# A change to a kernel

A Trainium2 kernel in Tile. Each change is traced through the code before it is run; then its result is given, and at the end why.

## The inputs

From the reference program:

~~~python
D_MODEL = 1024
BATCH = 1
SEQ = 512
DEPTH = 2
DEC_BATCH = 1
DEC_SEQ = 512
PAST_LEN = 128
N_MIXERS = 2
N_FGROUPS = 8
F_GROUP = D_MODEL // N_FGROUPS
HEAD_DIM = 128
N_HEADS = D_MODEL // HEAD_DIM
N_KV_HEADS = 2
KV_GROUP = N_HEADS // N_KV_HEADS
QKV_DIM = (N_HEADS + 2 * N_KV_HEADS) * HEAD_DIM
AXIS_DIM = HEAD_DIM // 2
ROPE_THETA = 10000.0
GRID_W = 64
Q_BLOCK = 128
D_FF = 4 * D_MODEL
EPS = 1e-6
kernel_name = "fourier_gqa_axial_hybrid_encoder"
_drawn_inputs = setup_inputs
def setup_inputs(seed: int = 0) -> dict:
    key = jax.random.key(seed)
    ks = jax.random.split(key, 16)
    n_a = (DEPTH + N_MIXERS - 1) // N_MIXERS
    n_b = DEPTH // N_MIXERS
    f32 = jnp.float32
    def w(k, shape, fan_in):
        return jax.random.normal(k, shape, f32) * (fan_in ** -0.5)
    def gain(k, shape):
        return 1.0 + 0.02 * jax.random.normal(k, shape, f32)
    return {
        "x_prompt": jax.random.normal(ks[0], (BATCH, SEQ, D_MODEL), f32),
        "x_sample": jax.random.normal(ks[1], (DEC_BATCH, DEC_SEQ, D_MODEL), f32),
        "fourier_norm": gain(ks[2], (n_a, D_MODEL)),
        "fourier_w_out": w(ks[3], (n_a, D_MODEL, D_MODEL), D_MODEL),
        "attn_norm": gain(ks[4], (n_b, D_MODEL)),
        "attn_w_qkv": w(ks[5], (n_b, D_MODEL, QKV_DIM), D_MODEL),
        "attn_q_norm": gain(ks[6], (n_b, HEAD_DIM)),
        "attn_k_norm": gain(ks[7], (n_b, HEAD_DIM)),
        "attn_w_o": w(ks[8], (n_b, N_HEADS * HEAD_DIM, D_MODEL), N_HEADS * HEAD_DIM),
        "mlp_norm": gain(ks[9], (DEPTH, D_MODEL)),
        "mlp_w_up": w(ks[10], (DEPTH, D_MODEL, D_FF), D_MODEL),
        "mlp_w_down": w(ks[11], (DEPTH, D_FF, D_MODEL), D_FF),
        "final_norm": gain(ks[12], (D_MODEL,)),
    }
def setup_inputs(seed=0):
    import zlib
    import numpy as np
    out = dict(_drawn_inputs(seed))
    spreads = {}
    factors = {'fourier_norm': 4.252,
     'attn_norm': 8.0,
     'attn_q_norm': 8.0,
     'attn_k_norm': 8.0,
     'final_norm': 2.895}
    for name, (base, spread) in spreads.items():
        noise = np.random.default_rng([zlib.crc32(name.encode()), seed]).standard_normal(out[name].shape)
        drawn = base * np.exp(spread * noise) if base else spread * noise
        out[name] = __import__('jax').numpy.asarray(drawn.astype(out[name].dtype))
    for name, factor in factors.items():
        out[name] = (out[name] * factor).astype(out[name].dtype)
    return out
~~~

## The kernel

This version passes the check below.

~~~python
import math
from contextlib import ExitStack
import numpy as np
import concourse.bass as bass
import concourse.tile as tile
from concourse import mybir
from concourse._compat import with_exitstack
from concourse.masks import make_identity
F32 = mybir.dt.float32
F32R = mybir.dt.float32r
BF16 = mybir.dt.bfloat16
AF = mybir.ActivationFunctionType
ALU = mybir.AluOpType
AX = mybir.AxisListType
P = 128
D = 1024
S = 512
NSEQ = 2
NT = S // P
KC = D // P
DFF = 4096
NF = DFF // P
NH = 8
NKV = 2
HD = 128
EPS = 1e-6
GRID_W = 64
ROPE_THETA = 10000.0
FG = 2
@with_exitstack
def trunk_kernel(ctx, tc, x_in, y_out, dcos, dsin, feat, rope, gfour, gcol, grow, gfin,
                 w_four, w_nyq, w_qkv, w_o, w_up, w_down):
    nc = tc.nc
    ctx.enter_context(nc.allow_low_precision(reason="operands split into float32r halves"))
    cons = ctx.enter_context(tc.tile_pool(name="cons", bufs=1))
    rawp = ctx.enter_context(tc.tile_pool(name="rawp", bufs=3))
    wp = ctx.enter_context(tc.tile_pool(name="wp", bufs=6))
    act = ctx.enter_context(tc.tile_pool(name="act", bufs=32))
    tmp = ctx.enter_context(tc.tile_pool(name="tmp", bufs=7))
    sm = ctx.enter_context(tc.tile_pool(name="sm", bufs=24))
    psp = ctx.enter_context(tc.tile_pool(name="psp", bufs=8, space=bass.MemoryType.PSUM))
    drm = ctx.enter_context(tc.tile_pool(name="drm", bufs=1, space=bass.MemoryType.DRAM))
    n_ = [0]
    def nm(s):
        n_[0] += 1
        return f"{s}_{n_[0]}"
    def slot(shape, dt):
        return act.tile(shape, dt, tag="u4", name=nm("u"))
    def tm(shape=(P, 512), dt=F32):
        return tmp.tile(list(shape), dt, tag="t2", name=nm("t"))
    def small(n=4):
        return sm.tile([P, n], F32, tag="s", name=nm("s"), padded_shape=[P, 8])
    def ps():
        return psp.tile([P, 512], F32, tag="ps", name=nm("ps"))
    def f32(ap):
        return ap.bitcast(F32)
    def mm3(out, lh, ll, rh, rl, first, last):
        nc.tensor.matmul(out, lh, rh, start=first, stop=False)
        nc.tensor.matmul(out, lh, rl, start=False, stop=False)
        nc.tensor.matmul(out, ll, rh, start=False, stop=last)
    def split(dst_hi, dst_lo, src):
        nc.scalar.copy(dst_hi, src)
        nc.vector.tensor_sub(dst_lo, src, f32(dst_hi))
    def split_scaled(dst_hi, dst_lo, src, scale):
        nc.scalar.activation(dst_hi, src, AF.Copy, scale=scale)
        nc.vector.scalar_tensor_tensor(dst_lo, src, scale, f32(dst_hi), ALU.mult, ALU.subtract)
    def load_w(src):
        raw = rawp.tile([P, 1024], F32, tag="raw", name=nm("raw"))
        nc.sync.dma_start(raw, src)
        w = wp.tile([P, 2, 1024], F32R, tag="w", name=nm("w"))
        split(w[:, 0], w[:, 1], raw)
        return w
    def sumsq(xt, out):
        junk = tm((P, 1024), BF16)
        nc.scalar.activation(junk, xt, AF.Square, accum_out=out)
    def rsqrt(out, ss, n, inv):
        v, s, t = small(n), small(n), small(n)
        nc.vector.tensor_scalar(v[:, :n], ss, inv, EPS, ALU.mult, ALU.add)
        nc.scalar.activation(s[:, :n], v[:, :n], AF.Sqrt)
        r = small(n)
        nc.vector.reciprocal(r[:, :n], s[:, :n])
        nc.vector.tensor_mul(t[:, :n], r[:, :n], r[:, :n])
        nc.vector.tensor_mul(t[:, :n], t[:, :n], v[:, :n])
        nc.vector.tensor_scalar(t[:, :n], t[:, :n], -0.5, 1.5, ALU.mult, ALU.add)
        nc.vector.tensor_mul(out, r[:, :n], t[:, :n])
    xa = {}
    def load_x(q, t):
        xa[q, t] = slot([P, D], F32)
        nc.sync.dma_start(xa[q, t], x_in[q][t * P : (t + 1) * P, :])
    def table(src, n):
        raw = rawp.tile([P, n], F32, tag="raw", name=nm("raw"))
        nc.sync.dma_start(raw, src)
        return raw
    gr = slot([P, D], F32)
    nc.sync.dma_start(gr, gfour.to_broadcast([P, D]))
    for t in range(2):
        load_x(0, t)
    raw = table(dcos, 3 * 258)
    tabs = [slot([P, D], F32R) for _ in range(2)]
    cosT = [t[:, :516].rearrange("p (a b) -> p a b", a=2) for t in tabs]
    for c in range(2):
        split(cosT[c][:, 0], cosT[c][:, 1], raw[:, c * 258 : (c + 1) * 258])
    altT = tabs[0][0:1, 516:774]
    nc.scalar.copy(altT, raw[0:1, 516:774])
    for t in range(2, NT):
        load_x(0, t)
    raw = table(dsin, 512)
    sinT = slot([P, 2, 512], F32R)
    split(sinT[:, 0], sinT[:, 1], raw)
    raw = table(feat, 846)
    fslot = slot([P, D], F32R)
    ft = fslot[:, :512].rearrange("p (a b) -> p a b", a=2)
    split(ft[:, 0], ft[:, 1], raw[:, :256])
    nyqT = fslot[0:8, 512:1024]
    nc.scalar.copy(nyqT, raw[0:8, 334:846])
    pickT = tabs[1][:, 516:594]
    nc.scalar.copy(pickT, raw[:, 256:334])
    gc = cons.tile([P, 3 * KC], F32, name="gc")
    nc.sync.dma_start(gc, gcol)
    for t in range(NT):
        load_x(1, t)
    ident = cons.tile([P, P], F32, name="ident")
    make_identity(nc, ident)
    mask = cons.tile([P, 1], F32, name="mask")
    nc.vector.memset(mask, 1.0)
    nc.vector.memset(mask[0:1, :], 0.0)
    ee, oo, ny = {}, {}, {}
    def front(q, c):
        ss, r = small(2), small(2)
        pm = []
        for i in range(2):
            xt = xa[q, 2 * c + i]
            sumsq(xt, ss[:, i : i + 1])
            xg = slot([P, D], F32)
            (nc.gpsimd if i else nc.vector).tensor_mul(xg, xt, gr)
            p, m = tm(), tm()
            nc.vector.tensor_add(p, xg[:, :512], xg[:, 512:])
            nc.vector.tensor_sub(m, xg[:, :512], xg[:, 512:])
            pm.append((p, m))
        rsqrt(r[:, :2], ss[:, :2], 2, 1.0 / D)
        (p1, m1), (p2, m2) = pm
        nc.scalar.activation(p1, p1, AF.Copy, scale=r[:, 0:1])
        nc.scalar.activation(m1, m1, AF.Copy, scale=r[:, 0:1])
        n32 = sm.tile([P, 16], F32, tag="n32", name=nm("n32"), bufs=2)
        n = sm.tile([P, 2, 16], F32R, tag="ny", name=nm("ny"), bufs=4)
        for k, op in ((0, ALU.add), (1, ALU.subtract)):
            nc.vector.scalar_tensor_tensor(n32[:, 8 * k : 8 * k + 8], m2[:, 0:512:64], r[:, 1:2],
                                           m1[:, 0:512:64], ALU.mult, op)
        split(n[:, 0], n[:, 1], n32)
        nc.vector.scalar_tensor_tensor(m2, m2, r[:, 1:2], m1, ALU.mult, ALU.subtract)
        if c == 0:
            nc.vector.scalar_tensor_tensor(m2[0:1, :], p2[0:1, :], r[0:1, 1:2], p1[0:1, :],
                                           ALU.mult, ALU.subtract)
        nc.vector.scalar_tensor_tensor(p2, p2, r[:, 1:2], p1, ALU.mult, ALU.add)
        e, o = slot([P, 2, 512], F32R), slot([P, 2, 512], F32R)
        split(e[:, 0], e[:, 1], p2)
        split(o[:, 0], o[:, 1], m2)
        ee[q, c], oo[q, c], ny[q, c] = e, o, n
    def seq_even(o, lh0, lh1, alt):
        for c in range(2):
            mm3(o, lh0[c], lh1[c], cosT[c][:, 0], cosT[c][:, 1], c == 0, False)
        nc.tensor.matmul(o, alt[0], altT, start=False, stop=False)
        nc.tensor.matmul(o, alt[1], altT, start=False, stop=True)
    def seq_nyq(q):
        o = ps()
        seq_even(o[0:8, :258], [ny[q, c][:, 0, 0:8] for c in range(2)],
                 [ny[q, c][:, 1, 0:8] for c in range(2)],
                 [ny[q, 0][0:1, i, 8:16] for i in range(2)])
        an = slot([P, 2, 258], F32R)
        split(an[0:8, 0], an[0:8, 1], o[0:8, :258])
        return an
    def seq_stage(q, j):
        js = slice(j * P, (j + 1) * P)
        o, v = ps(), ps()
        seq_even(o[:, :258], [ee[q, c][:, 0, js] for c in range(2)],
                 [ee[q, c][:, 1, js] for c in range(2)],
                 [oo[q, 0][0:1, i, js] for i in range(2)])
        for c in range(2):
            cs = slice(c * 256, (c + 1) * 256)
            mm3(v[:, :256], oo[q, c][:, 0, js], oo[q, c][:, 1, js],
                sinT[:, 0, cs], sinT[:, 1, cs], c == 0, c == 1)
        a, b = slot([P, 2, 258], F32R), tm((P, 2, 256), F32R)
        split(a[:, 0], a[:, 1], o[:, :258])
        split(b[:, 0], b[:, 1], v[:, :256])
        return a, b
    u256 = cons.tile([P, 4, 2, 34], F32R, name="u256")
    nc.gpsimd.memset(f32(u256), 0.0)
    n256 = cons.tile([72, 34], F32R, name="n256")
    nc.gpsimd.memset(f32(n256), 0.0)
    uv, un = {}, {}
    def feat_stage(q, j, a, b, an, en):
        u, v = ps(), ps()
        mm3(u[:, :258], ft[:, 0, 0:P], ft[:, 1, 0:P], a[:, 0], a[:, 1], True, False)
        nyt = nyqT[:, j * P : (j + 1) * P]
        nc.tensor.matmul(u[:, :258], nyt, an[0:8, 0], start=False, stop=False)
        nc.tensor.matmul(u[:, :258], nyt, an[0:8, 1], start=False, stop=True)
        mm3(v[:, :256], ft[:, 0, P:], ft[:, 1, P:], b[:, 0], b[:, 1], True, True)
        ent = pickT[:, 6 - 2 * j : 78 - 2 * j]
        nc.tensor.matmul(en[0:72, :258], ent, a[:, 0], start=j == 0, stop=False)
        nc.tensor.matmul(en[0:72, :258], ent, a[:, 1], start=False, stop=j == 3)
        t = slot([P, 2, 512], F32R)
        split(t[:, 0, 0:256], t[:, 1, 0:256], u[:, :256])
        split(u256[:, j, 0, 32 * q : 32 * q + 1], u256[:, j, 1, 32 * q : 32 * q + 1], u[:, 256:257])
        split(t[:, 0, 256:], t[:, 1, 256:], v[:, :256])
        uv[q, j] = t
    def nyq_out(q, en):
        t = slot([P, 256], F32R)
        for d, src in ((t[0:72], en[0:72, :256]), (n256[:, 32 * q : 32 * q + 1], en[0:72, 256:257])):
            nc.scalar.copy(d, src)
            nc.vector.tensor_sub(d[64:72], src[64:72], f32(d[64:72]))
        un[q] = t
    for q in range(NSEQ):
        for c in range(2):
            front(q, c)
    for q in range(NSEQ):
        an, en, prev = seq_nyq(q), ps(), None
        for j in range(4):
            ab = seq_stage(q, j)
            if prev is not None:
                feat_stage(q, j - 1, *prev, an, en)
            prev = ab
        feat_stage(q, 3, *prev, an, en)
        nyq_out(q, en)
    def load_fold(j, op):
        ra = rawp.tile([P, 1024], F32, tag="raw", name=nm("raw"))
        rb = rawp.tile([P, 1024], F32, tag="raw", name=nm("raw"))
        nc.sync.dma_start(ra, w_four[0, j])
        nc.sync.dma_start(rb, w_four[1, j])
        nc.gpsimd.tensor_tensor(ra, ra, rb, op)
        return ra
    def product(o, lhs, ws, extra=None):
        for k in range(4):
            (lh, ll), (wh, wl) = lhs[k], ws[k]
            a, b = k == 0, k == 3 and extra is None
            for l, w, first, last in ((lh, wh, a, False), (lh, wl, False, False), (ll, wh, False, b)):
                for i in range(2):
                    nc.tensor.matmul(o[i], l, w[:, i * 512 : (i + 1) * 512], start=first, stop=last)
        if extra is not None:
            for i in range(2):
                nc.tensor.matmul(o[i], extra[0], extra[1][:, i * 512 : (i + 1) * 512],
                                 start=False, stop=True)
    we, wo = [], []
    for j in range(4):
        ra = load_fold(j, ALU.add)
        w = wp.tile([P, 2, 1024], F32R, tag="w", name=nm("w"))
        split(w[:, 0], w[:, 1], ra)
        we.append((w[:, 0], w[:, 1]))
    ra = rawp.tile([P, 1024], F32, tag="raw", name=nm("raw"))
    rb = rawp.tile([P, 1024], F32, tag="raw", name=nm("raw"))
    nc.sync.dma_start(ra[0:72], w_nyq[0])
    nc.sync.dma_start(rb[0:72], w_nyq[1])
    nc.gpsimd.tensor_sub(ra[0:72], ra[0:72], rb[0:72])
    wn = wp.tile([P, 2, 1024], F32R, tag="w", name=nm("w"))[0:72, 0]
    nc.scalar.copy(wn, ra[0:72])
    nc.vector.tensor_sub(wn[32:64], ra[32:64], f32(wn[32:64]))
    for j in range(4):
        ra = load_fold(j, ALU.subtract)
        wh, wl = slot([P, 1024], F32R), slot([P, 1024], F32R)
        split(wh, wl, ra)
        wo.append((wh, wl))
    for q in range(NSEQ):
        for i in range(2):
            o = (ps(), ps())
            ns = slice(i * P, (i + 1) * P)
            product(o, [(uv[q, k][:, 0, ns], uv[q, k][:, 1, ns]) for k in range(4)], we,
                    (un[q][0:72, ns], wn))
            xe, xo = xa[q, 2 * i], xa[q, 2 * i + 1]
            for h in range(2):
                sl = slice(h * 512, (h + 1) * 512)
                nc.vector.tensor_add(xe[:, sl], o[h], xe[:, sl])
                if i == 0:
                    nc.vector.scalar_tensor_tensor(xo[:, sl], o[h], mask, xo[:, sl],
                                                   ALU.mult, ALU.add)
                else:
                    nc.vector.tensor_add(xo[:, sl], o[h], xo[:, sl])
    o = (ps(), ps())
    product((o[0][0:34], o[1][0:34]), [(u256[:, k, 0], u256[:, k, 1]) for k in range(4)], we, (n256, wn))
    for q in range(NSEQ):
        for h in range(2):
            sl = slice(h * 512, (h + 1) * 512)
            nc.vector.tensor_add(xa[q, 1][0:1, sl], o[h][32 * q : 32 * q + 1, :], xa[q, 1][0:1, sl])
    for q in range(NSEQ):
        for i in range(2):
            o = (ps(), ps())
            ns = slice(256 + i * P, 256 + (i + 1) * P)
            product(o, [(uv[q, k][:, 0, ns], uv[q, k][:, 1, ns]) for k in range(4)], wo)
            xe, xo = xa[q, 2 * i], xa[q, 2 * i + 1]
            for h in range(2):
                sl = slice(h * 512, (h + 1) * 512)
                nc.vector.tensor_add(xe[:, sl], o[h], xe[:, sl])
                nc.vector.tensor_sub(xo[:, sl], xo[:, sl], o[h])
    def proj_acc(parts, ws, cols):
        o = (ps(), ps())
        n = len(parts)
        for k in range(n):
            hi, lo = parts[k][:, 0, cols], parts[k][:, 1, cols]
            w = ws[k]
            a, b = k == 0, k == n - 1
            nc.tensor.matmul(o[0], hi, w[:, 0, 0:512], start=a, stop=False)
            nc.tensor.matmul(o[1], hi, w[:, 0, 512:1024], start=a, stop=False)
            nc.tensor.matmul(o[0], hi, w[:, 1, 0:512], start=False, stop=False)
            nc.tensor.matmul(o[1], hi, w[:, 1, 512:1024], start=False, stop=False)
            nc.tensor.matmul(o[0], lo, w[:, 0, 0:512], start=False, stop=b)
            nc.tensor.matmul(o[1], lo, w[:, 0, 512:1024], start=False, stop=b)
        return o
    def out_proj(src, w_ap, q, t, kh, ws):
        o = proj_acc([src[q, 4 * kh + k] for k in range(4)], ws, slice(t * P, (t + 1) * P))
        for i in range(2):
            sl = slice(i * 512, (i + 1) * 512)
            nc.vector.tensor_add(xa[q, t][:, sl], o[i], xa[q, t][:, sl])
    def make_hT(q, g0):
        tiles = []
        for k in range(KC):
            pt = ps()
            for t in range(NT):
                nc.tensor.transpose(pt[:, t * P : (t + 1) * P],
                                    xa[q, t][:, k * P : (k + 1) * P], ident)
            h = slot([P, 2, 512], F32R)
            split_scaled(h[:, 0], h[:, 1], pt, gc[:, g0 + k : g0 + k + 1])
            tiles.append(h)
        return tiles
    def stats(q):
        ss = small(NT)
        for t in range(NT):
            sumsq(xa[q, t], ss[:, t : t + 1])
        return ss
    def rms2(q):
        ss, v, r = stats(q), small(NT), sm.tile([P, NT], F32, tag="r2", name=nm("r2"), bufs=4)
        nc.vector.tensor_scalar(v[:, :NT], ss[:, :NT], 1.0 / D, EPS, ALU.mult, ALU.add)
        nc.vector.reciprocal(r, v[:, :NT])
        return r
    def mlp(l, hT, r2):
        def up(fc):
            w = load_w(w_up[l, fc])
            o = (ps(), ps())
            for k in range(KC):
                wh, wl = w[:, 0, k * P : (k + 1) * P], w[:, 1, k * P : (k + 1) * P]
                a, b = k == 0, k == KC - 1
                for q in range(NSEQ):
                    nc.tensor.matmul(o[q], wh, hT[q][k][:, 0], start=a, stop=False)
                    nc.tensor.matmul(o[q], wh, hT[q][k][:, 1], start=False, stop=False)
                for q in range(NSEQ):
                    nc.tensor.matmul(o[q], wl, hT[q][k][:, 0], start=False, stop=b)
            res = []
            for q in range(NSEQ):
                r, a = tm(), tm()
                nc.scalar.activation(r, o[q], AF.Relu)
                nc.vector.tensor_mul(a, r, r)
                t = slot([P, 2, 512], F32R)
                split(t[:, 0], t[:, 1], a)
                res.append(t)
            return res
        def down(g, ats, last):
            ws = [load_w(w_down[l, g * FG + i]) for i in range(FG)]
            for q in range(NSEQ):
                for t in range(NT):
                    o = proj_acc([ats[i][q] for i in range(FG)], ws, slice(t * P, (t + 1) * P))
                    for i in range(2):
                        sl = slice(i * 512, (i + 1) * 512)
                        nc.vector.scalar_tensor_tensor(
                            xa[q, t][:, sl], o[i], r2[q][:, t : t + 1], xa[q, t][:, sl],
                            ALU.mult, ALU.add)
                    if last is not None:
                        last(q, t)
        pend = None
        for g in range(NF // FG):
            ats = [up(g * FG + i) for i in range(FG)]
            if pend is not None:
                down(g - 1, pend, None)
            pend = ats
        return lambda last: down(NF // FG - 1, pend, last)
    hT = [make_hT(0, 0), make_hT(1, 0)]
    r2 = [rms2(0), rms2(1)]
    fin = mlp(0, hT, r2)
    park = drm.tile([NSEQ, NT, P, D], F32, name="park")
    def parked(q, t):
        nc.sync.dma_start(park[q, t], xa[q, t])
    fin(parked)
    hT = [make_hT(0, KC), make_hT(1, KC)]
    rs = []
    for q in range(NSEQ):
        ss = stats(q)
        r = sm.tile([P, NT], F32, tag="rs", name=nm("rs"), bufs=2)
        rsqrt(r, ss[:, :NT], NT, 1.0 / D)
        rs.append(r)
    gb = tm((P, 4, HD))
    nc.sync.dma_start(gb, grow.to_broadcast([P, 4, HD]) if hasattr(grow, "to_broadcast") else grow)
    rraw = rawp.tile([P, 2, NT, HD], F32, tag="raw", name=nm("raw"))
    nc.sync.dma_start(rraw, rope)
    rt = {}
    for which, sc in (("q", HD ** -0.5), ("k", 1.0)):
        r = slot([P, 2, NT, HD], F32)
        gi = 0 if which == "q" else 2
        for i in range(2):
            for t in range(NT):
                nc.vector.scalar_tensor_tensor(r[:, i, t], rraw[:, i, t], sc, gb[:, gi + i],
                                               ALU.mult, ALU.mult)
        rt[which] = r
    def qkv(cg, q, t, ws):
        o = ps()
        cols = slice(t * P, (t + 1) * P)
        for k in range(KC):
            w = ws[k // 2]
            c = (k % 2) * 512
            mm3(o, hT[q][k][:, 0, cols], hT[q][k][:, 1, cols],
                w[:, 0, c : c + 512], w[:, 1, c : c + 512], k == 0, k == KC - 1)
        return o
    def norm_rope(raw, nh, table, t, outs):
        ss, r = small(nh), small(nh)
        junk = tm((P, nh * HD), BF16)
        for h in range(nh):
            nc.scalar.activation(junk[:, h * HD : (h + 1) * HD], raw[:, h * HD : (h + 1) * HD],
                                 AF.Square, accum_out=ss[:, h : h + 1])
        rsqrt(r[:, :nh], ss[:, :nh], nh, 1.0 / HD)
        t1, t2 = tm((P, nh * HD)), tm((P, nh * HD))
        for h in range(nh):
            hsl = slice(h * HD, (h + 1) * HD)
            nc.vector.scalar_tensor_tensor(t1[:, hsl], raw[:, hsl], r[:, h : h + 1],
                                           table[:, 0, t], ALU.mult, ALU.mult)
            rv = raw[:, hsl].rearrange("p (a b c) -> p a b c", a=2, b=2)
            tv = t2[:, hsl].rearrange("p (a b c) -> p a b c", a=2, b=2)
            sv = table[:, 1, t].rearrange("p (a b c) -> p a b c", a=2, b=2)
            for b in range(2):
                nc.vector.scalar_tensor_tensor(tv[:, :, b], rv[:, :, 1 - b], r[:, h : h + 1],
                                               sv[:, :, b], ALU.mult, ALU.mult)
        for dst, h0, n in outs:
            sl = slice(h0 * HD, (h0 + n) * HD)
            nc.vector.tensor_add(dst, t1[:, sl], t2[:, sl])
    vt, kr, kT, qr = {}, {}, {}, {}
    for cg in (2, 0, 1):
        ws = [load_w(w_qkv[cg, u]) for u in range(4)]
        for q in range(NSEQ):
            if cg == 2:
                vt[q] = (slot([P, NT, 256], F32R), slot([P, NT, 256], F32R))
                kr[q] = slot([P, NT, 256], F32)
            else:
                for i in range(2):
                    qr[q, 2 * cg + i] = slot([P, NT, 256], F32)
            for t in range(NT):
                o = qkv(cg, q, t, ws)
                r = rs[q][:, t : t + 1]
                if cg == 2:
                    raw = tm((P, 256))
                    nc.scalar.activation(raw, o[:, :256], AF.Copy, scale=r)
                    split_scaled(vt[q][0][:, t], vt[q][1][:, t], o[:, 256:], r)
                    norm_rope(raw, NKV, rt["k"], t, [(kr[q][:, t], 0, 2)])
                else:
                    raw = tm()
                    nc.scalar.activation(raw, o, AF.Copy, scale=r)
                    norm_rope(raw, 4, rt["q"], t,
                              [(qr[q, 2 * cg + i][:, t], 2 * i, 2) for i in range(2)])
            if cg == 2:
                for h in range(NKV):
                    pt = ps()
                    for t in range(NT):
                        nc.tensor.transpose(pt[:, t * P : (t + 1) * P],
                                            kr[q][:, t, h * HD : (h + 1) * HD], ident)
                    kk = slot([P, 2, 512], F32R)
                    split(kk[:, 0], kk[:, 1], pt)
                    kT[q, h] = kk
    oT = {}
    def transpose_q(q, h):
        pt = ps()
        c = (h % 2) * HD
        for t in range(NT):
            nc.tensor.transpose(pt[:, t * P : (t + 1) * P], qr[q, h // 2][:, t, c : c + HD], ident)
        qT = slot([P, 2, 512], F32R)
        split(qT[:, 0], qT[:, 1], pt)
        return qT
    def scores(q, h, qT, t):
        kk = kT[q, h // 4]
        s = ps()
        cols = slice(t * P, (t + 1) * P)
        mm3(s, qT[:, 0, cols], qT[:, 1, cols], kk[:, 0], kk[:, 1], True, True)
        m, sm_ = small(1), small(1)
        nc.vector.tensor_reduce(m[:, :1], s, AX.X, ALU.max, negate=True)
        p = tm()
        nc.scalar.activation(p, s, AF.Exp, bias=m[:, :1], accum_out=sm_[:, :1])
        nc.vector.reciprocal(sm_[:, :1], sm_[:, :1])
        nc.gpsimd.tensor_scalar(p, p, sm_[:, :1], 1.0, ALU.mult, ALU.mult)
        return p
    def transpose_p(probs, sc):
        pt = ps()
        for t in range(NT):
            nc.tensor.transpose(pt[:, t * P : (t + 1) * P], probs[t][:, sc * P : (sc + 1) * P], ident)
        k = slot([P, 2, 512], F32R)
        split(k[:, 0], k[:, 1], pt)
        return k
    def values(q, h, pts):
        o = ps()
        c = (h // 4) * HD
        for sc in range(NT):
            vh, vl = vt[q][0][:, sc, c : c + HD], vt[q][1][:, sc, c : c + HD]
            mm3(o, vh, vl, pts[sc][:, 0], pts[sc][:, 1], sc == 0, sc == NT - 1)
        t = slot([P, 2, 512], F32R)
        split(t[:, 0], t[:, 1], o)
        oT[q, h] = t
    heads = [(q, h) for q in range(NSEQ) for h in range(NH)]
    qT = transpose_q(*heads[0])
    probs = None
    for n in range(len(heads) + 1):
        pts, nxt = [], []
        for t in range(NT):
            if probs is not None:
                pts.append(transpose_p(probs, t))
            if n < len(heads):
                nxt.append(scores(*heads[n], qT, t))
        if n + 1 < len(heads):
            qT = transpose_q(*heads[n + 1])
        if probs is not None:
            values(*heads[n - 1], pts)
        probs = nxt
    for kh in range(2):
        ws = [load_w(w_o[4 * kh + k]) for k in range(4)]
        for q in range(NSEQ):
            for t in range(NT):
                if kh == 0:
                    xa[q, t] = slot([P, D], F32)
                    nc.sync.dma_start(xa[q, t], park[q, t])
                out_proj(oT, w_o, q, t, kh, ws)
    hT = [make_hT(0, 2 * KC), make_hT(1, 2 * KC)]
    r2 = [rms2(0), rms2(1)]
    fin = mlp(1, hT, r2)
    gf = rawp.tile([P, D], F32, tag="raw", name="gf")
    nc.sync.dma_start(gf, gfin.to_broadcast([P, D]))
    def finish(q, t):
        ss, r = small(1), small(1)
        sumsq(xa[q, t], ss[:, :1])
        rsqrt(r[:, :1], ss[:, :1], 1, 1.0 / D)
        y = slot([P, D], F32)
        nc.vector.scalar_tensor_tensor(y, xa[q, t], r[:, :1], gf, ALU.mult, ALU.mult)
        nc.sync.dma_start(y_out[q][t * P : (t + 1) * P, :], y)
    fin(finish)
TOK = np.concatenate([np.arange(128), [256], np.arange(511, 384, -1),
                      np.arange(128, 256), np.arange(384, 256, -1)])
_D0 = np.arange(8)[:, None] * 128
FEA = np.concatenate([(_D0 + np.arange(64)).reshape(-1),
                      (_D0 + np.concatenate([[64], np.arange(127, 64, -1)])).reshape(-1)])
def _constants():
    f = np.float32
    s = np.arange(256)[:, None]
    n = np.arange(258)[None, :]
    ang = 2.0 * np.pi * ((s * n) % S) / S
    even, odd = (n % 2 == 0) * 1.0, (n % 2 == 1) * 1.0
    co = np.cos(ang)
    co[0] = even[0]
    co[:, 257] = 0.0
    alt = np.zeros((P, 258))
    alt[0, :257] = -odd[0, :257]
    dcos = np.concatenate([co[:P], co[P:], alt], axis=1).astype(f)
    si = np.sin(ang[:, :256])
    si[0] = 0.0
    dsin = np.concatenate([si[:P], si[P:]], axis=1).astype(f)
    d = np.arange(64)[:, None]
    e = np.arange(64)[None, :]
    a2 = 2.0 * np.pi * ((d * e) % P) / P
    norm = 1.0 / math.sqrt(S * P)
    c2, s2 = np.cos(a2), np.sin(a2)
    c2[0] = (e[0] % 2 == 0) * 1.0
    c2[:, 0] = (d[:, 0] % 2 == 0) * 1.0
    feat = np.zeros((P, 846))
    for g in range(2):
        sl = slice(64 * g, 64 * g + 64)
        feat[sl, 64 * g : 64 * g + 64] = c2 * norm
        feat[sl, P + 64 * g : P + 64 * g + 64] = s2 * norm
        for r in (0, 32, 64):
            feat[sl, 256 + 6 + g + r] = (d[:, 0] % 2) * norm
        for j in range(4):
            c0 = 334 + j * P + 64 * g
            feat[2 * j + g, c0 : c0 + 64] = (e[0] % 2) * norm
    feat = feat.astype(f)
    row = np.repeat(np.arange(S // GRID_W, dtype=f), GRID_W)
    col = np.tile(np.arange(GRID_W, dtype=f), S // GRID_W)
    inv = (f(ROPE_THETA) ** (-np.arange(0, HD // 2, 2, dtype=f) / f(HD // 2))).astype(f)
    ar, ac = row[:, None] * inv[None, :], col[:, None] * inv[None, :]
    c = np.concatenate([np.cos(ar), np.cos(ar), np.cos(ac), np.cos(ac)], axis=1).astype(f)
    sn = np.concatenate([-np.sin(ar), np.sin(ar), -np.sin(ac), np.sin(ac)], axis=1).astype(f)
    rope = np.stack([c, sn])[:, TOK].reshape(2, NT, P, HD).transpose(2, 0, 1, 3)
    return dcos, dsin, feat, np.ascontiguousarray(rope)
def kernel(**inputs):
    import concourse.bacc as _bacc
    import concourse.tile as _tile
    from concourse.bass_utils import run_bass_kernel_spmd as _run
    i = {k: np.asarray(v) for k, v in inputs.items()}
    dcos, dsin, feat, rope = _constants()
    def cols(g):
        return g[FEA].reshape(KC, P).T
    def rows(x):
        return x.reshape(S, D)[TOK][:, FEA]
    swap = np.arange(HD).reshape(2, 2, 32)[:, ::-1].reshape(HD)
    qg, kg = i["attn_q_norm"][0], i["attn_k_norm"][0]
    wf = i["fourier_w_out"][0][:, FEA]
    arrays = {
        "x0": rows(i["x_prompt"]),
        "x1": rows(i["x_sample"]),
        "dcos": dcos,
        "dsin": dsin,
        "feat": feat,
        "rope": rope,
        "gfour": i["fourier_norm"][:, FEA],
        "gcol": np.concatenate([cols(i["mlp_norm"][0]), cols(i["attn_norm"][0]),
                                cols(i["mlp_norm"][1])], axis=1),
        "grow": np.stack([qg, qg[swap], kg, kg[swap]])[None],
        "gfin": i["final_norm"][None, FEA],
        "w_four": wf[FEA].reshape(2, 4, P, D),
        "w_nyq": np.stack([np.tile(wf[0::P], (9, 1)), np.tile(wf[64::P], (9, 1))]),
        "w_qkv": i["attn_w_qkv"][0][FEA].reshape(4, 2, P, 3, 512).transpose(3, 0, 2, 1, 4).reshape(3, 4, P, 1024),
        "w_o": i["attn_w_o"][0][:, FEA].reshape(KC, P, D),
        "w_up": i["mlp_w_up"][:, FEA].reshape(2, KC, P, NF, P).transpose(0, 3, 2, 1, 4).reshape(2, NF, P, 1024),
        "w_down": i["mlp_w_down"][:, :, FEA].reshape(2, NF, P, D),
    }
    arrays = {k: np.ascontiguousarray(v) for k, v in arrays.items()}
    nc = _bacc.Bacc("TRN2", target_bir_lowering=False, num_devices=1)
    ap = {k: nc.dram_tensor(k, v.shape, mybir.dt.from_np(v.dtype), kind="ExternalInput").ap()
          for k, v in arrays.items()}
    outs = [nc.dram_tensor(f"y{q}", (S, D), F32, kind="ExternalOutput").ap() for q in range(2)]
    with _tile.TileContext(nc) as tc:
        trunk_kernel(tc, [ap["x0"], ap["x1"]], outs, ap["dcos"], ap["dsin"], ap["feat"], ap["rope"],
                     ap["gfour"], ap["gcol"], ap["grow"], ap["gfin"], ap["w_four"], ap["w_nyq"],
                     ap["w_qkv"],
                     ap["w_o"], ap["w_up"], ap["w_down"])
    r = _run(nc, [arrays], core_ids=[0])
    ys = []
    for q in range(NSEQ):
        y = np.empty((S, D), np.float32)
        y[np.ix_(TOK, FEA)] = r.results[0][f"y{q}"]
        ys.append(y.reshape(1, S, D))
    return tuple(ys)
~~~

## The check

Each version is built for the chip and then run in the instruction-level simulator with its race detector on. The run must end, and the outputs must be finite and agree with the reference within bounds. A version can fail by a data race, a semaphore race, a deadlock, NaN or inf, wrong values, a read of memory that it has not written, or a refusal by the build. The simulator fills memory that was never written with NaN and refuses most reads of bytes that still belong to an earlier tile. Tile gives a tile its slot at its first write; tiles of one tag take their slots in the order in which the code first writes them, while other ready work may be reordered; a deadlock over slots is found when the kernel is built.

## Change 1, to the kernel above

~~~diff
--- before.py
+++ after.py
@@ -58,9 +58,9 @@
         nc.tensor.matmul(out, lh, rh, start=first, stop=False)
         nc.tensor.matmul(out, lh, rl, start=False, stop=False)
         nc.tensor.matmul(out, ll, rh, start=False, stop=last)
-    def split(dst_hi, dst_lo, src):
+    def split(dst_hi, dst_lo, src, eng=nc.vector):
         nc.scalar.copy(dst_hi, src)
-        nc.vector.tensor_sub(dst_lo, src, f32(dst_hi))
+        eng.tensor_sub(dst_lo, src, f32(dst_hi))
     def split_scaled(dst_hi, dst_lo, src, scale):
         nc.scalar.activation(dst_hi, src, AF.Copy, scale=scale)
         nc.vector.scalar_tensor_tensor(dst_lo, src, scale, f32(dst_hi), ALU.mult, ALU.subtract)
@@ -74,15 +74,19 @@
         junk = tm((P, 1024), BF16)
         nc.scalar.activation(junk, xt, AF.Square, accum_out=out)
     def rsqrt(out, ss, n, inv):
-        v, s, t = small(n), small(n), small(n)
-        nc.vector.tensor_scalar(v[:, :n], ss, inv, EPS, ALU.mult, ALU.add)
-        nc.scalar.activation(s[:, :n], v[:, :n], AF.Sqrt)
-        r = small(n)
-        nc.vector.reciprocal(r[:, :n], s[:, :n])
-        nc.vector.tensor_mul(t[:, :n], r[:, :n], r[:, :n])
-        nc.vector.tensor_mul(t[:, :n], t[:, :n], v[:, :n])
-        nc.vector.tensor_scalar(t[:, :n], t[:, :n], -0.5, 1.5, ALU.mult, ALU.add)
-        nc.vector.tensor_mul(out, r[:, :n], t[:, :n])
+        for step in rsqrt_steps(out, ss, n, inv):
+            step()
+    def rsqrt_steps(out, ss, n, inv):
+        v, s, t, r = [small(n)[:, :n] for _ in range(4)]
+        return [
+            lambda: nc.vector.tensor_scalar(v, ss, inv, EPS, ALU.mult, ALU.add),
+            lambda: nc.scalar.activation(s, v, AF.Sqrt),
+            lambda: nc.vector.reciprocal(r, s),
+            lambda: nc.vector.tensor_mul(t, r, r),
+            lambda: nc.vector.tensor_mul(t, t, v),
+            lambda: nc.vector.tensor_scalar(t, t, -0.5, 1.5, ALU.mult, ALU.add),
+            lambda: nc.vector.tensor_mul(out, r, t),
+        ]
     xa = {}
     def load_x(q, t):
         xa[q, t] = slot([P, D], F32)
@@ -91,102 +95,116 @@
         raw = rawp.tile([P, n], F32, tag="raw", name=nm("raw"))
         nc.sync.dma_start(raw, src)
         return raw
-    gr = slot([P, D], F32)
-    nc.sync.dma_start(gr, gfour.to_broadcast([P, D]))
-    for t in range(2):
-        load_x(0, t)
-    raw = table(dcos, 3 * 258)
-    tabs = [slot([P, D], F32R) for _ in range(2)]
-    cosT = [t[:, :516].rearrange("p (a b) -> p a b", a=2) for t in tabs]
-    for c in range(2):
-        split(cosT[c][:, 0], cosT[c][:, 1], raw[:, c * 258 : (c + 1) * 258])
-    altT = tabs[0][0:1, 516:774]
-    nc.scalar.copy(altT, raw[0:1, 516:774])
-    for t in range(2, NT):
-        load_x(0, t)
-    raw = table(dsin, 512)
-    sinT = slot([P, 2, 512], F32R)
-    split(sinT[:, 0], sinT[:, 1], raw)
-    raw = table(feat, 846)
-    fslot = slot([P, D], F32R)
-    ft = fslot[:, :512].rearrange("p (a b) -> p a b", a=2)
-    split(ft[:, 0], ft[:, 1], raw[:, :256])
-    nyqT = fslot[0:8, 512:1024]
-    nc.scalar.copy(nyqT, raw[0:8, 334:846])
-    pickT = tabs[1][:, 516:594]
-    nc.scalar.copy(pickT, raw[:, 256:334])
-    gc = cons.tile([P, 3 * KC], F32, name="gc")
-    nc.sync.dma_start(gc, gcol)
-    for t in range(NT):
-        load_x(1, t)
-    ident = cons.tile([P, P], F32, name="ident")
-    make_identity(nc, ident)
+    def w_pair(src, n):
+        a = rawp.tile([P, D], F32, tag="raw", name=nm("raw"))
+        b = slot([P, D], F32)
+        nc.sync.dma_start(a[:n], src[0])
+        nc.sync.dma_start(b[:n], src[1])
+        return a, b
+    def begin():
+        load_x(0, 0)
+        gr = slot([P, D], F32)
+        nc.sync.dma_start(gr, gfour.to_broadcast([P, D]))
+        load_x(0, 1)
+        rcos = table(dcos, 3 * 258)
+        load_x(0, 2)
+        load_x(0, 3)
+        rsin = table(dsin, 512)
+        rft = table(feat, 846)
+        gc = cons.tile([P, 3 * KC], F32, name="gc")
+        nc.sync.dma_start(gc, gcol)
+        return gr, rcos, rsin, rft, gc
+    one = small(1)
+    nc.vector.memset(one[:, :1], 1.0)
+    nc.scalar.activation(one[:, :1], one[:, :1], AF.Sqrt)
     mask = cons.tile([P, 1], F32, name="mask")
     nc.vector.memset(mask, 1.0)
     nc.vector.memset(mask[0:1, :], 0.0)
+    u256 = cons.tile([P, 4, 2, 34], F32R, name="u256")
+    nc.gpsimd.memset(f32(u256), 0.0)
+    n256 = cons.tile([72, 34], F32R, name="n256")
+    nc.gpsimd.memset(f32(n256), 0.0)
+    ident = cons.tile([P, P], F32, name="ident")
+    make_identity(nc, ident)
+    gr, rcos, rsin, rft, gc = begin()
+    tabs = [slot([P, D], F32R) for _ in range(2)]
+    cosT = [t[:, :516].rearrange("p (a b) -> p a b", a=2) for t in tabs]
+    altT = tabs[0][0:1, 516:774]
+    pickT = tabs[1][:, 516:594]
+    sinT = slot([P, 2, 512], F32R)
+    fslot = slot([P, D], F32R)
+    ft = fslot[:, :512].rearrange("p (a b) -> p a b", a=2)
+    nyqT = fslot[0:8, 512:1024]
+    def table_cos():
+        for c in range(2):
+            split(cosT[c][:, 0], cosT[c][:, 1], rcos[:, c * 258 : (c + 1) * 258])
+        nc.scalar.copy(altT, rcos[0:1, 516:774])
+    def table_rest():
+        split(sinT[:, 0], sinT[:, 1], rsin, nc.gpsimd)
+        split(ft[:, 0], ft[:, 1], rft[:, :256], nc.gpsimd)
+        nc.scalar.copy(nyqT, rft[0:8, 334:846])
+        nc.scalar.copy(pickT, rft[:, 256:334])
     ee, oo, ny = {}, {}, {}
-    def front(q, c):
-        ss, r = small(2), small(2)
-        pm = []
+    def front(q, c, engs, lo_eng, fill=()):
+        fill = list(fill)
+        ss, xg, r = small(2), [], small(2)
         for i in range(2):
             xt = xa[q, 2 * c + i]
             sumsq(xt, ss[:, i : i + 1])
-            xg = slot([P, D], F32)
-            (nc.gpsimd if i else nc.vector).tensor_mul(xg, xt, gr)
-            p, m = tm(), tm()
-            nc.vector.tensor_add(p, xg[:, :512], xg[:, 512:])
-            nc.vector.tensor_sub(m, xg[:, :512], xg[:, 512:])
-            pm.append((p, m))
-        rsqrt(r[:, :2], ss[:, :2], 2, 1.0 / D)
-        (p1, m1), (p2, m2) = pm
+            xg.append(slot([P, D], F32))
+            engs[i].tensor_mul(xg[i], xt, gr)
+        p1, m1, p2, m2 = tm(), tm(), tm(), tm()
+        nc.vector.tensor_add(p1, xg[0][:, :512], xg[0][:, 512:])
+        nc.vector.tensor_sub(m1, xg[0][:, :512], xg[0][:, 512:])
+        steps = rsqrt_steps(r[:, :2], ss[:, :2], 2, 1.0 / D)
+        steps[0]()
+        steps[1]()
+        for f in fill:
+            f()
+        steps[2]()
+        steps[3]()
+        steps[4]()
+        nc.vector.tensor_sub(m2, xg[1][:, :512], xg[1][:, 512:])
+        steps[5]()
+        steps[6]()
+        nc.vector.tensor_add(p2, xg[1][:, :512], xg[1][:, 512:])
+        nc.scalar.activation(m1, m1, AF.Copy, scale=r[:, 0:1])
         nc.scalar.activation(p1, p1, AF.Copy, scale=r[:, 0:1])
-        nc.scalar.activation(m1, m1, AF.Copy, scale=r[:, 0:1])
         n32 = sm.tile([P, 16], F32, tag="n32", name=nm("n32"), bufs=2)
         n = sm.tile([P, 2, 16], F32R, tag="ny", name=nm("ny"), bufs=4)
         for k, op in ((0, ALU.add), (1, ALU.subtract)):
             nc.vector.scalar_tensor_tensor(n32[:, 8 * k : 8 * k + 8], m2[:, 0:512:64], r[:, 1:2],
                                            m1[:, 0:512:64], ALU.mult, op)
-        split(n[:, 0], n[:, 1], n32)
         nc.vector.scalar_tensor_tensor(m2, m2, r[:, 1:2], m1, ALU.mult, ALU.subtract)
         if c == 0:
             nc.vector.scalar_tensor_tensor(m2[0:1, :], p2[0:1, :], r[0:1, 1:2], p1[0:1, :],
                                            ALU.mult, ALU.subtract)
         nc.vector.scalar_tensor_tensor(p2, p2, r[:, 1:2], p1, ALU.mult, ALU.add)
+        split(n[:, 0], n[:, 1], n32)
         e, o = slot([P, 2, 512], F32R), slot([P, 2, 512], F32R)
-        split(e[:, 0], e[:, 1], p2)
-        split(o[:, 0], o[:, 1], m2)
+        split(o[:, 0], o[:, 1], m2, lo_eng)
+        split(e[:, 0], e[:, 1], p2, lo_eng)
         ee[q, c], oo[q, c], ny[q, c] = e, o, n
-    def seq_even(o, lh0, lh1, alt):
-        for c in range(2):
-            mm3(o, lh0[c], lh1[c], cosT[c][:, 0], cosT[c][:, 1], c == 0, False)
-        nc.tensor.matmul(o, alt[0], altT, start=False, stop=False)
-        nc.tensor.matmul(o, alt[1], altT, start=False, stop=True)
-    def seq_nyq(q):
-        o = ps()
-        seq_even(o[0:8, :258], [ny[q, c][:, 0, 0:8] for c in range(2)],
-                 [ny[q, c][:, 1, 0:8] for c in range(2)],
-                 [ny[q, 0][0:1, i, 8:16] for i in range(2)])
-        an = slot([P, 2, 258], F32R)
-        split(an[0:8, 0], an[0:8, 1], o[0:8, :258])
-        return an
-    def seq_stage(q, j):
+    def seq_even(o, lhs, alt, c):
+        mm3(o, lhs[0], lhs[1], cosT[c][:, 0], cosT[c][:, 1], c == 0, c == 1)
+        if c == 0:
+            nc.tensor.matmul(o, alt[0], altT, start=False, stop=False)
+            nc.tensor.matmul(o, alt[1], altT, start=False, stop=False)
+    def seq_nyq(q, c, o):
+        seq_even(o[0:8, :258], [ny[q, c][:, i, 0:8] for i in range(2)],
+                 [ny[q, 0][0:1, i, 8:16] for i in range(2)], c)
+    def seq_part(q, j, c, o, v):
         js = slice(j * P, (j + 1) * P)
-        o, v = ps(), ps()
-        seq_even(o[:, :258], [ee[q, c][:, 0, js] for c in range(2)],
-                 [ee[q, c][:, 1, js] for c in range(2)],
-                 [oo[q, 0][0:1, i, js] for i in range(2)])
-        for c in range(2):
-            cs = slice(c * 256, (c + 1) * 256)
-            mm3(v[:, :256], oo[q, c][:, 0, js], oo[q, c][:, 1, js],
-                sinT[:, 0, cs], sinT[:, 1, cs], c == 0, c == 1)
+        seq_even(o[:, :258], [ee[q, c][:, i, js] for i in range(2)],
+                 [oo[q, 0][0:1, i, js] for i in range(2)], c)
+        cs = slice(c * 256, (c + 1) * 256)
+        mm3(v[:, :256], oo[q, c][:, 0, js], oo[q, c][:, 1, js],
+            sinT[:, 0, cs], sinT[:, 1, cs], c == 0, c == 1)
+    def seq_evac(o, v):
         a, b = slot([P, 2, 258], F32R), tm((P, 2, 256), F32R)
         split(a[:, 0], a[:, 1], o[:, :258])
         split(b[:, 0], b[:, 1], v[:, :256])
         return a, b
-    u256 = cons.tile([P, 4, 2, 34], F32R, name="u256")
-    nc.gpsimd.memset(f32(u256), 0.0)
-    n256 = cons.tile([72, 34], F32R, name="n256")
-    nc.gpsimd.memset(f32(n256), 0.0)
     uv, un = {}, {}
     def feat_stage(q, j, a, b, an, en):
         u, v = ps(), ps()
@@ -209,25 +227,50 @@
             nc.scalar.copy(d, src)
             nc.vector.tensor_sub(d[64:72], src[64:72], f32(d[64:72]))
         un[q] = t
-    for q in range(NSEQ):
-        for c in range(2):
-            front(q, c)
-    for q in range(NSEQ):
-        an, en, prev = seq_nyq(q), ps(), None
+    def transform(q, between=lambda j: None, mid=lambda: None):
+        on, ov = ps(), [(ps(), ps()) for _ in range(3)]
+        seq_nyq(q, 0, on)
+        for j in range(3):
+            seq_part(q, j, 0, *ov[j])
+        mid()
+        en = ps()
+        seq_nyq(q, 1, on)
+        an = slot([P, 2, 258], F32R)
+        split(an[0:8, 0], an[0:8, 1], on[0:8, :258])
+        prev = None
         for j in range(4):
-            ab = seq_stage(q, j)
+            if j == 3:
+                ov.append((ps(), ps()))
+                seq_part(q, j, 0, *ov[j])
+            seq_part(q, j, 1, *ov[j])
+            ab = seq_evac(*ov[j])
             if prev is not None:
                 feat_stage(q, j - 1, *prev, an, en)
             prev = ab
+            between(j)
         feat_stage(q, 3, *prev, an, en)
         nyq_out(q, en)
-    def load_fold(j, op):
-        ra = rawp.tile([P, 1024], F32, tag="raw", name=nm("raw"))
-        rb = rawp.tile([P, 1024], F32, tag="raw", name=nm("raw"))
-        nc.sync.dma_start(ra, w_four[0, j])
-        nc.sync.dma_start(rb, w_four[1, j])
-        nc.gpsimd.tensor_tensor(ra, ra, rb, op)
-        return ra
+    we, wo = [], []
+    def fold(j, a, b):
+        e = slot([P, D], F32)
+        nc.vector.tensor_add(e, a, b)
+        nc.gpsimd.tensor_sub(a, a, b)
+        w = wp.tile([P, 2, 1024], F32R, tag="w", name=nm("w"))
+        split(w[:, 0], w[:, 1], e)
+        we.append((w[:, 0], w[:, 1]))
+        if j < 2:
+            w = wp.tile([P, 2, 1024], F32R, tag="w", name=nm("w"))
+            hi, lo = w[:, 0], w[:, 1]
+        else:
+            hi, lo = slot([P, 1024], F32R), slot([P, 1024], F32R)
+        split(hi, lo, a, nc.gpsimd)
+        wo.append((hi, lo))
+    def fold_nyq(a, b):
+        wn = slot([P, 1024], F32R)[0:72]
+        nc.vector.tensor_sub(a[0:72], a[0:72], b[0:72])
+        nc.scalar.copy(wn, a[0:72])
+        nc.vector.tensor_sub(wn[32:64], a[32:64], f32(wn[32:64]))
+        return wn
     def product(o, lhs, ws, extra=None):
         for k in range(4):
             (lh, ll), (wh, wl) = lhs[k], ws[k]
@@ -239,56 +282,67 @@
             for i in range(2):
                 nc.tensor.matmul(o[i], extra[0], extra[1][:, i * 512 : (i + 1) * 512],
                                  start=False, stop=True)
-    we, wo = [], []
-    for j in range(4):
-        ra = load_fold(j, ALU.add)
-        w = wp.tile([P, 2, 1024], F32R, tag="w", name=nm("w"))
-        split(w[:, 0], w[:, 1], ra)
-        we.append((w[:, 0], w[:, 1]))
-    ra = rawp.tile([P, 1024], F32, tag="raw", name=nm("raw"))
-    rb = rawp.tile([P, 1024], F32, tag="raw", name=nm("raw"))
-    nc.sync.dma_start(ra[0:72], w_nyq[0])
-    nc.sync.dma_start(rb[0:72], w_nyq[1])
-    nc.gpsimd.tensor_sub(ra[0:72], ra[0:72], rb[0:72])
-    wn = wp.tile([P, 2, 1024], F32R, tag="w", name=nm("w"))[0:72, 0]
-    nc.scalar.copy(wn, ra[0:72])
-    nc.vector.tensor_sub(wn[32:64], ra[32:64], f32(wn[32:64]))
-    for j in range(4):
-        ra = load_fold(j, ALU.subtract)
-        wh, wl = slot([P, 1024], F32R), slot([P, 1024], F32R)
-        split(wh, wl, ra)
-        wo.append((wh, wl))
-    for q in range(NSEQ):
-        for i in range(2):
-            o = (ps(), ps())
-            ns = slice(i * P, (i + 1) * P)
-            product(o, [(uv[q, k][:, 0, ns], uv[q, k][:, 1, ns]) for k in range(4)], we,
-                    (un[q][0:72, ns], wn))
-            xe, xo = xa[q, 2 * i], xa[q, 2 * i + 1]
+    def even_out(q, i):
+        o = (ps(), ps())
+        ns = slice(i * P, (i + 1) * P)
+        product(o, [(uv[q, k][:, 0, ns], uv[q, k][:, 1, ns]) for k in range(4)], we,
+                (un[q][0:72, ns], wn))
+        xe, xo = xa[q, 2 * i], xa[q, 2 * i + 1]
+        for h in range(2):
+            sl = slice(h * 512, (h + 1) * 512)
+            nc.vector.tensor_add(xe[:, sl], o[h], xe[:, sl])
+            if i == 0:
+                nc.vector.scalar_tensor_tensor(xo[:, sl], o[h], mask, xo[:, sl], ALU.mult, ALU.add)
+            else:
+                nc.vector.tensor_add(xo[:, sl], o[h], xo[:, sl])
+    def row256_out():
+        o = (ps(), ps())
+        product((o[0][0:34], o[1][0:34]), [(u256[:, k, 0], u256[:, k, 1]) for k in range(4)], we, (n256, wn))
+        for q in range(NSEQ):
             for h in range(2):
                 sl = slice(h * 512, (h + 1) * 512)
-                nc.vector.tensor_add(xe[:, sl], o[h], xe[:, sl])
-                if i == 0:
-                    nc.vector.scalar_tensor_tensor(xo[:, sl], o[h], mask, xo[:, sl],
-                                                   ALU.mult, ALU.add)
-                else:
-                    nc.vector.tensor_add(xo[:, sl], o[h], xo[:, sl])
-    o = (ps(), ps())
-    product((o[0][0:34], o[1][0:34]), [(u256[:, k, 0], u256[:, k, 1]) for k in range(4)], we, (n256, wn))
-    for q in range(NSEQ):
+                nc.vector.tensor_add(xa[q, 1][0:1, sl], o[h][32 * q : 32 * q + 1, :], xa[q, 1][0:1, sl])
+    def odd_out(q, i):
+        o = (ps(), ps())
+        ns = slice(256 + i * P, 256 + (i + 1) * P)
+        product(o, [(uv[q, k][:, 0, ns], uv[q, k][:, 1, ns]) for k in range(4)], wo)
+        xe, xo = xa[q, 2 * i], xa[q, 2 * i + 1]
         for h in range(2):
             sl = slice(h * 512, (h + 1) * 512)
-            nc.vector.tensor_add(xa[q, 1][0:1, sl], o[h][32 * q : 32 * q + 1, :], xa[q, 1][0:1, sl])
-    for q in range(NSEQ):
-        for i in range(2):
-            o = (ps(), ps())
-            ns = slice(256 + i * P, 256 + (i + 1) * P)
-            product(o, [(uv[q, k][:, 0, ns], uv[q, k][:, 1, ns]) for k in range(4)], wo)
-            xe, xo = xa[q, 2 * i], xa[q, 2 * i + 1]
-            for h in range(2):
-                sl = slice(h * 512, (h + 1) * 512)
-                nc.vector.tensor_add(xe[:, sl], o[h], xe[:, sl])
-                nc.vector.tensor_sub(xo[:, sl], xo[:, sl], o[h])
+            nc.vector.tensor_add(xe[:, sl], o[h], xe[:, sl])
+            nc.vector.tensor_sub(xo[:, sl], xo[:, sl], o[h])
+    ET = mybir.EngineType
+    with tc.manual_schedule(engines={ET.PE, ET.Activation, ET.DVE, ET.Pool, ET.SP}):
+        pairs = []
+        front(0, 0, (nc.vector, nc.gpsimd), nc.vector, [table_cos])
+        def mid():
+            table_rest()
+            for j in range(2):
+                pairs.append(w_pair(w_four[:, j], P))
+            front(0, 1, (nc.vector, nc.gpsimd), nc.vector)
+        def between(j):
+            fold(j, *pairs[j])
+            if j < 2:
+                pairs.append(w_pair(w_four[:, j + 2], P))
+                load_x(1, j)
+            if j == 2:
+                pairs.append(w_pair(w_nyq, 72))
+                for t in range(2, NT):
+                    load_x(1, t)
+        transform(0, between, mid)
+        wn = fold_nyq(*pairs[4])
+        even_out(0, 0)
+        front(1, 0, (nc.vector, nc.gpsimd), nc.gpsimd)
+        even_out(0, 1)
+        odd_out(0, 0)
+        front(1, 1, (nc.vector, nc.gpsimd), nc.gpsimd)
+        odd_out(0, 1)
+        transform(1)
+        even_out(1, 0)
+        even_out(1, 1)
+        row256_out()
+        odd_out(1, 0)
+        odd_out(1, 1)
     def proj_acc(parts, ws, cols):
         o = (ps(), ps())
         n = len(parts)
~~~

### Trace

1. The diff in its order.
 - `split` gets an `eng` argument for the low half.
 - `rsqrt` becomes `rsqrt_steps`: four `small` tiles (tag `s`) and seven lambdas.
 - `w_pair`: one `raw` tile and one `u4` tile, loaded from `src[0]` and `src[1]`.
 - `begin` reorders the first loads and holds three `raw` tiles.
 - `one`, `mask`, `u256`, `n256` and `ident` are written first.
 - `table_cos` and `table_rest` are deferred.
 - `front` interleaves its steps; some low halves go to GpSimd.
 - `seq_even`, `seq_nyq` and `seq_part` work per `c`; `transform` keeps `on` and three pairs of PSUM tiles open.
 - `fold` and `fold_nyq` use tags `w` and `u4`.
 - `even_out`, `row256_out` and `odd_out` become functions, called inside `tc.manual_schedule` over five engines.

2. Engine legality of `eng`. Is a GpSimd split ever given PSUM? The calls with `nc.gpsimd` take `rsin`, `rft`, the raw tile `a`, and `p2`/`m2` for q=1. All are SBUF. `seq_evac`, `feat_stage` and `an`, whose sources are PSUM, keep the default `nc.vector`. The operands have equal shapes and start at partition 0. Closed.

3. `rsqrt_steps`. The comprehension slices each tile to `[:, :n]`. The order is v, s=sqrt(v), r=1/s, t=r*r, t*v, 1.5-0.5t, out=r*t, as before. The lambdas capture locals of one call, not a changing loop variable. `front` runs steps 0 to 6 once each, in order. Tag `s` holds 24 and a front takes six; the order of the steps is as before, so the values are unchanged.

4. `front` arithmetic. `m2` and `p2` are first written between steps 4 and 6, from `xg[1]`, before their readers. `m1` and `p1` are scaled in place by `r[:, 0:1]` after step 6. `n32` reads unscaled `m2` and scaled `m1` before `m2` is overwritten. For c=0 the row-0 write reads `p2` before the line that updates `p2`. `split(n[:, 0], n[:, 1], n32)` moves later, but nothing overwrites `n32`. `n32` has two buffers, and by the third front the first has been read.

5. Deferred tables. Does anything read them early? `table_cos` runs as fill in `front(0, 0)`; the first reader is `seq_nyq(0, 0, on)`, which also reads `altT`. `seq_part(0, j, 0)` reads `sinT[:, 0, 0:256]`, and `sinT` is written by `table_rest`, which runs inside `mid()`. The code of `transform` calls `seq_part(q, j, 0, *ov[j])` for j=0..2 and only then `mid()`. So the matmul into `v` names `sinT` as moving operand before any line has written it.

6. Could an earlier call write it? `table_rest` is called in one place only, the first line of `mid`. `front(0, 0, ..., [table_cos])` passes only `table_cos`. `sinT = slot([P, 2, 512], F32R)` allocates and writes nothing. In `transform(0, between, mid)` the sequence is: `seq_nyq(0, 0, on)`; `seq_part(0, 0, 0)`, whose `mm3(v[:, :256], oo..., sinT[:, 0, cs], sinT[:, 1, cs], True, False)` reads columns 0:256 of both halves; the same for j=1 and j=2; then `mid()` with `split(sinT[:, 0], sinT[:, 1], rsin, nc.gpsimd)`. Tile records dependencies as instructions are traced, so a read traced before the write gets no edge from it; the later write would instead have to wait for the read. The manual schedule keeps PE in written order as well.

7. What does that read meet? Tile gives a slot at the first write, and `sinT` has none when the first `seq_part` is traced. Either the tile is refused as read before written, or the matmul reads bytes that nobody wrote for it. Both are the same fault: a read of memory never written under that name. It does not depend on timing.

8. PSUM. `on` plus six `ov` tiles make 7 banks. `on` is read by the `an` split ahead of the loop, and in iteration j=0 `ov[0]` is evacuated. `feat_stage(0, 0)` first writes u, v and `en` after `ov[1]` is evacuated: 2+2+1=5 live. At j=3 the fourth pair fits. Every accumulator has its own bank, starts at c=0 and stops at c=1, so no `first_mm` clears another group.

9. Tag `raw`, three slots. `rcos`, `rsin` and `rft` fill them. a0 follows `rcos`, a1 follows `rsin` (its readers are in `table_rest`, ahead), a2 follows `rft`, a3 follows a0 after `fold(0)`, and the Nyquist tile follows a1 after `fold(1)`. `pairs` has entries 0..4 when used. No cycle.

10. Tag `w`: four `we` and two `wo` tiles make exactly 6; the next request is the MLP's, after every `product`. Tag `u4`, 32 slots: through `fold(3)` live are x 8, gr 1, tables 4, q=0 halves 4, an 1, current a 1, uv 3, wo 4, plus b3, the Nyquist b and e: 29. After that the q=0 halves go, and the fronts for q=1 stay below this. Tag `t2`, 7 slots: a front holds four, the stages two `b`. All fit.

11. Output adds. `row256_out` comes after both transforms, so `u256` and `n256` are complete; it only reorders sums into row 0 of `xa[q, 1]`. `load_x(1, t)` precedes `front(1, t // 2)`. `wn` is assigned before the first `even_out`. These hold.

12. Weighing. Slots, banks and arithmetic hold. The one fault is in step 5: three `seq_part` calls read `sinT` before `table_rest`, its only writer, is called. It is certain on every schedule and is met before any later stage. The forecast is a read of memory not written.

Verdict before the run: it reads memory that it has not written, or goes out of bounds (chance of passing: 4 in 100).

### Result

The version read memory that it had not written, or went out of bounds.

~~~text
RuntimeError: Attempt to read data for sbuf tensor u_12_113 (id: 22) accessed memory that's uninitialized
~~~

## Trying a fix

Steps 5 and 6 found this fault. Counting the `nm` calls from `one` as 1 makes `sinT` number 12, so `u_12` in the message's `u_12_113` is `sinT`. Its split must be issued before the first `seq_part`; the tables read only by `feat_stage` can stay in `mid`.

~~~diff
--- before.py
+++ after.py
@@ -140,6 +140,6 @@
             split(cosT[c][:, 0], cosT[c][:, 1], rcos[:, c * 258 : (c + 1) * 258])
         nc.scalar.copy(altT, rcos[0:1, 516:774])
+        split(sinT[:, 0], sinT[:, 1], rsin, nc.gpsimd)
     def table_rest():
-        split(sinT[:, 0], sinT[:, 1], rsin, nc.gpsimd)
         split(ft[:, 0], ft[:, 1], rft[:, :256], nc.gpsimd)
         nc.scalar.copy(nyqT, rft[0:8, 334:846])
~~~

`table_cos` runs inside `front(0, 0)`, so both halves of `sinT` are written before any `seq_part`. `ft`, `nyqT` and `pickT` are still written in `mid`, ahead of `feat_stage`. No tile is added; tag `u4` merely gives `sinT` its slot before the first `e` and `o`, and `rsin` is released earlier. The remaining risk is a later fault under the manual schedule that the first stop hid, but the counted slots and banks fit. Chance of passing: 88 in 100.

The patched version passed the check.

The pass confirms that writing `sinT` inside `table_cos` cures the fault and that no second one stopped the check; the patched version was not run on a chip. It defers one split less far, to `front(0, 0)` in place of `mid`: on ScalarE the high copy from `rsin` now stands before the scaling of `m1` and `p1` in `front(0, 0)`. The other deferred tables stay in `mid`, ahead of `feat_stage`, so no other place needs mending.

## Why change 1 failed

The deciding rule, that memory never written may as a rule not be read, comes from the check and its message. Before the change, `sinT` was split at the top of the kernel, ahead of every `front` and `seq_stage`, and that order protected the read. A chip would be harmed too (not run): by the code, leftover bytes would enter three `v` sums for q = 0, and the later c = 1 matmuls only add to them.

The trace in hindsight. Step 5 decided it by following the calls in `transform` down to `mid()`, and step 6 confirmed that `table_rest` has one caller.

Step 4 is false in "`m2` and `p2` are first written between steps 4 and 6": `m2` is, but `p2` is written after `steps[6]()`. Step 8 is false in "Every accumulator has its own bank, starts at c=0 and stops at c=1": `en` starts at `j == 0` and stops at `j == 3`, and `u` and `v` of `feat_stage` open and close within one call. Neither touches the finding.

Step 6's claim that the manual schedule keeps PE in written order rests on the printed `with tc.manual_schedule` line, which lists `ET.PE`. Of the two outcomes in step 7, the message fits the read of bytes that nobody wrote. The patched version's pass settles the slot and bank doubts for the check.

To carry over. When table preparation is moved into a callback, list every read inside the function that runs before it invokes that callback, and check that each tile read there has already been written.
